# A change to a kernel

A Trainium2 kernel in raw Bass for eight cores. Each change is traced through the code before it is run; then its result is given, and at the end why.

## The inputs

From the reference program:

~~~python
D_MODEL = 1024
BATCH = 8
SEQ = 4096
DEPTH = 1
HEAD_DIM = 64
A_HEADS = D_MODEL // (2 * HEAD_DIM)
A_KV_HEADS = max(1, A_HEADS // 4)
A_WINDOW = 128
B_HEADS = D_MODEL // (2 * HEAD_DIM)
B_PATTERNS = ((128, 1), (512, 4), (2048, 16))
BLOCK = 128
ROPE_THETA = 10000.0
EPS = 1e-6
NEG = -1e30
A_WIDTH = A_HEADS * HEAD_DIM
A_KV_WIDTH = A_KV_HEADS * HEAD_DIM
B_WIDTH = B_HEADS * HEAD_DIM
MIX_WIDTH = A_WIDTH + B_WIDTH
IN_SPLITS = (A_WIDTH, A_KV_WIDTH, A_KV_WIDTH, A_WIDTH, B_WIDTH, B_WIDTH, B_WIDTH, B_WIDTH)
IN_WIDTH = sum(IN_SPLITS)
def setup_inputs(seed: int = 0) -> dict:
    key = jax.random.key(seed)
    ks = jax.random.split(key, 10)
    f32 = jnp.float32
    x = jax.random.normal(ks[0], (BATCH, SEQ, D_MODEL), f32)
    norm_gain = 1.0 + 0.1 * jax.random.normal(ks[1], (DEPTH, D_MODEL), f32)
    w_in = jax.random.normal(ks[2], (DEPTH, D_MODEL, IN_WIDTH), f32) * D_MODEL ** -0.5
    q_norm_a = 1.0 + 0.1 * jax.random.normal(ks[3], (DEPTH, HEAD_DIM), f32)
    k_norm_a = 1.0 + 0.1 * jax.random.normal(ks[4], (DEPTH, HEAD_DIM), f32)
    sinks_a = 0.5 * jax.random.normal(ks[5], (DEPTH, A_HEADS), f32)
    q_norm_b = 1.0 + 0.1 * jax.random.normal(ks[6], (DEPTH, HEAD_DIM), f32)
    k_norm_b = 1.0 + 0.1 * jax.random.normal(ks[7], (DEPTH, HEAD_DIM), f32)
    w_out = jax.random.normal(ks[8], (DEPTH, MIX_WIDTH, D_MODEL), f32) * MIX_WIDTH ** -0.5
    return {"x": x, "norm_gain": norm_gain, "w_in": w_in,
            "q_norm_a": q_norm_a, "k_norm_a": k_norm_a, "sinks_a": sinks_a,
            "q_norm_b": q_norm_b, "k_norm_b": k_norm_b, "w_out": w_out}
~~~

## The kernel

This version passes the check below. Parts that the changes do not touch are left out, as marked.

~~~python
import math
import numpy as np
import ml_dtypes
import concourse.bass as bass
import concourse.mybir as mybir
from collections import namedtuple
from contextlib import ExitStack
from concourse.bass_utils import run_bass_kernel_spmd
F32 = mybir.dt.float32
BF16 = mybir.dt.bfloat16
AF = mybir.ActivationFunctionType
ALU = mybir.AluOpType
S = 4096
D = 1024
E_IN = 3328
NCORES = 8
EPS = 1e-6
TB = 512
NTB = S // TB
NR, NA, NJJ = 4, 4, 32
C_QA, C_KA, C_VA, C_GA, C_QB, C_KB, C_VB, C_GB = 0, 512, 640, 768, 1280, 1792, 2304, 2816
QK = ([(C_QA + 128 * i, 0, "q", i) for i in range(4)] + [(C_KA, 1, "k", 0)]
      + [(C_QB + 128 * i, 2, "q", 4 + i) for i in range(4)]
      + [(C_KB + 128 * i, 3, "k", 1 + i) for i in range(4)])
NQK = len(QK)
GATE = [C_GA + 128 * i for i in range(4)] + [C_GB + 128 * i for i in range(4)]
# ... lines 27 to 45 stand in the diff
    sinT = dt("sinT", [128, S], F32, "ExternalInput")
    masks = dt("masks", [NMASK, 128, 2, 512], BF16, "ExternalInput")
    ident = dt("ident", [128, 128], BF16, "ExternalInput")
    bones = dt("bones", [128, 128], BF16, "ExternalInput")
    rmat = dt("rmat", [128, 128], BF16, "ExternalInput")
    out = dt("out", [S, D], F32, "ExternalOutput")
    QTs = dt("QTs", [8, 128, S], BF16, "Internal")
    KTs = dt("KTs", [5, 128, S], BF16, "Internal")
    GTs = dt("GTs", [8, 128, S], BF16, "Internal")
    Vs = dt("Vs", [S, 5, 128], BF16, "Internal")
    MTs = dt("MTs", [8, 128, S], BF16, "Internal")
    with ExitStack() as ctx:
        sem = lambda n: ctx.enter_context(nc.semaphore(n))
        sems = lambda n, k: [sem(f"{n}{i}") for i in range(k)]
# ... lines 60 to 66 stand in the diff
                                   Vs=Vs, MTs=MTs))
        output(nc, sem, sems, dict(x=x, MTs=MTs, out=out), wo16, d_wo)
    return nc
def project(nc, sem, sems, T, ident_sb, wo16, d_wo, d_const):
    with ExitStack() as c1:
# ... lines 72 to 120 stand in the diff
                e.wait_ge(s_vb, n * 4 + i + 1)
            elif kind == "va":
                e.wait_ge(s_va, n * 4 + i + 1)
            else:
                e.wait_ge(s_g16, n * 8 + i + 1)
        def tensor(e):
            def transposes(k):
                e.wait_ge(s_xs16, k + 1)
                if k == 0:
                    e.wait_ge(d_const, 5 * 16)
                if k >= 1:
                    e.wait_ge(s_xsT, k)
                for c in range(8):
                    i = e.transpose(out=tr_ps[:, c, :], in_=xs16[k % 4][:, c * 128:(c + 1) * 128], identity=ident_sb[:])
                i.then_inc(s_tr, 1)
            def project_fm(n, g, col):
# ... lines 137 to 143 stand in the diff
                i.then_inc(s_pj, 1)
            def norm_and_rotate(k):
                e.wait_ge(s_sq, k + 1)
                if k >= 2:
                    e.wait_ge(s_lnv, k - 1)
                e.matmul(ms_ps[k % 2][:], lhsT=bones_sb[:], rhs=sq16[k % NCH][:], start=True, stop=True).then_inc(s_ms, 1)
                e.wait_ge(s_qc, k + 1)
# ... lines 151 to 199 stand in the diff
                    e.wait_ge(d_const, 5 * 16)
                if k >= NCH:
                    e.wait_ge(s_ms, k - NCH + 1)
                e.activation(out=sq16[cs][:], in_=pj_ps[g % NPJ][:], func=AF.Square).then_inc(s_sq, 1)
                if k >= NCH:
                    e.wait_ge(s_rot, k - NCH + 1)
                gc = QK[i][1]
                e.activation(out=qc16[cs][:], in_=pj_ps[g % NPJ][:], func=AF.Identity,
                             scale=gv[:, gc:gc + 1]).then_inc(s_qc, 1)
            def inverse_norm(n, i):
                k = chain(n, i)
# ... lines 211 to 257 stand in the diff
                    e.wait_ge(d_cs[n % 2], 32 * (n // 2 + 1))
                if k >= NCH:
                    e.wait_ge(s_tc, k - NCH + 1)
                e.scalar_tensor_tensor(out=ta[cs][:], in0=pj_ps[g % NPJ][:], scalar=gv[:, gc:gc + 1], in1=cosb[n % 2][:],
                                       op0=ALU.mult, op1=ALU.mult).then_inc(s_ta, 1)
                e.wait_ge(s_rot, k + 1)
                e.tensor_tensor(out=tb[cs][:], in0=rot_ps[k % 2][:], in1=sinb[n % 2][:], op=ALU.mult).then_inc(s_tb, 1)
            def normalise(n, i):
# ... lines 266 to 367 stand in the diff
            block.vector(vector)
            block.gpsimd(gpsimd)
            block.sync(sync)
M_A1, M_B1, M_B4, M_B4F, M_B16, M_B16F = range(6)
NMASK = 6
LAG = 3
NWIN, NU = 2, 16
Job = namedtuple("Job", "u w c dil n r half mask col0 group first last")
Group = namedtuple("Group", "u w c kind n r last fin")
def make_jobs():
    jobs, groups = [], []
    for u in range(NU):
        w, c = u // 8, u % 8
        plans = []
        if c >= 4:
            for r in range(NR):
                plans.append(("res", 0, r, [(16, 0, r, h, M_B16, 0) for h in range(2)] if w else [(16, 0, r, 0, M_B16F, 0)]))
        for n in range(4 * w, 4 * w + 4):
            m1 = M_A1 if c < 4 else M_B1
            work = [(1, n, 0, h, m1, 128 if n == 0 and h == 0 else 0) for h in range(2)]
            if c >= 4:
                work += [(4, n, 0, h, M_B4, 0) for h in range(2)] if n else [(4, n, 0, 0, M_B4F, 0)]
            plans.append(("tok", n, 0, work))
        for kind, n, r, work in plans:
            for i, (dil, jn, jr, half, mask, col0) in enumerate(work):
                jobs.append(Job(u, w, c, dil, jn, jr, half, mask, col0, len(groups), i == 0, i == len(work) - 1))
            fin = sum(g.kind == "tok" for g in groups)
            groups.append(Group(u, w, c, kind, n, r, len(jobs) - 1, fin))
    return jobs, groups
JOBS, GROUPS_OUT = make_jobs()
NJ = len(JOBS)
ENDS = {g.last: i for i, g in enumerate(GROUPS_OUT)}
NFIN = sum(g.kind == "tok" for g in GROUPS_OUT)
UEND = [1 + max(k for k, j in enumerate(JOBS) if j.u == u) for u in range(NU)]
FEND = [4 * (u + 1) for u in range(NU)]
def attend(nc, sem, sems, T):
    with ExitStack() as c2:
        sb = lambda n, s, d: c2.enter_context(nc.sbuf_tensor(n, s, d))
        ps = lambda n, s, d: c2.enter_context(nc.psum_tensor(n, s, d))
        NP, W = 6, S // NWIN
# ... lines 408 to 418 left out
        tot = [sb(f"tot{i}", [128, 2, TB], F32) for i in range(2)]
        Rt = [sb(f"Rt{i}", [128, TB], F32) for i in range(2)]
        M1 = [sb(f"M1_{i}", [128, TB], F32) for i in range(2)]
        Mx = [sb(f"Mx{i}", [128, TB], BF16) for i in range(2)]
        st_ps = [ps(f"st_ps{i}", [128, 2, 512], F32) for i in range(2)]
        ol_ps = [ps(f"ol_ps{i}", [128, 2, 512], F32) for i in range(2)]
        d_c2 = sem("d_c2")
        d_q, d_k, d_g, d_mx = sems("d_q", 2), sems("d_k", 2), sems("d_g", 2), sems("d_mx", 2)
        d_v1, d_v4, d_v16 = sems("d_v1", 2), sems("d_v4", 2), sems("d_v16", 2)
        s_sink, s_ones = sem("s_sink"), sem("s_ones")
        s_st, s_exp, s_mask, s_pv = sem("s_st"), sem("s_exp"), sem("s_mask"), sem("s_pv")
        s_read = sem("s_read")
        s_ln, s_rec, s_m1, s_mg = sem("s_ln"), sem("s_rec"), sem("s_m1"), sem("s_mg")
        def b_groups(g):
            return sum(G.c >= 4 for G in GROUPS_OUT[:g])
# ... lines 434 to 440 left out
        def tensor(e):
            def scores(k):
                J = JOBS[k]
                sl, st = J.u % 2, st_ps[k % 2]
                if k == 0 or JOBS[k - 1].u != J.u:
                    e.wait_ge(d_k[sl], 16 * sum(2 if v % 8 < 4 else 1 for v in range(sl, J.u + 1, 2)))
# ... lines 447 to 449 left out
                tokens = lambda t: t.rearrange("p (n q j) -> p n q j", q=16, j=NJJ)
                quarter = lambda t: t.rearrange("p (n r i) -> p n r i", r=NR, i=128)
                def qk(t0, queries, col, width):
                    for h in range(2):
                        p = slice(64 * h, 64 * h + 64)
                        i = e.matmul(st[:, h, col:col + width], lhsT=Kc[sl][p, t0:t0 + 127 * J.dil + 1:J.dil],
# ... lines 456 to 458 left out
                if J.dil == 1:
                    def run(kb, qb, m, col):
                        return qk(TB * J.n + 128 * kb, lambda t: tokens(t)[:, nq, :, 8 * qb:8 * (qb + m)], col, 128 * m)
# ... lines 462 to 466 left out
                elif J.dil == 4:
                    def res(n, r, col):
                        return qk(TB * n + r, lambda t: quarter(t)[:, nq, r, :], col, 128)
                    if J.mask == M_B4F:
                        for r in range(NR):
# ... lines 472 to 487 left out
            def values(k):
# ... lines 489 to 492 left out
                if J.dil == 16 and first_of_unit:
                    e.wait_ge(d_v16[sl], 256 * sum(v % 8 >= 4 for v in range(sl, J.u + 1, 2)))
                if J.dil == 1 and J.half == 0 and J.n == 4 * J.w:
                    e.wait_ge(d_v1[sl], 16 * (J.u // 2 + 1))
                if J.dil == 4 and J.half == 0 and J.n == 4 * J.w:
                    e.wait_ge(d_v4[sl], 64 * sum(v % 8 >= 4 for v in range(sl, J.u + 1, 2)))
# ... lines 499 to 556 left out
        def scalar(e):
            e.wait_ge(d_c2, 32)
            e.activation(out=sinkb[:], in_=sinkb[:], func=AF.Exp).then_inc(s_sink, 1)
            e.wait_ge(s_sink, 1)
            def exponentials(k):
# ... lines 562 to 565 left out
                e.activation(out=Pb[k % NP][:, :, J.col0:], in_=st_ps[k % 2][:, :, J.col0:], func=AF.Exp).then_inc(s_exp, 1)
            def reciprocal(g):
                G = GROUPS_OUT[g]
# ... lines 569 to 571 left out
                if G.c < 4:
                    e.wait_ge(s_pv, G.last + 1)
                    e.activation(out=Rt[f % 2][:], in_=ol_ps[g % 2][:, 1, :], func=AF.Ln,
                                 bias=sinkb[:, G.c:G.c + 1]).then_inc(s_ln, 1)
                else:
                    e.wait_ge(s_read, b_groups(g + 1))
                    e.activation(out=Rt[f % 2][:], in_=tot[f % 2][:, 1, :], func=AF.Ln).then_inc(s_ln, 1)
                e.wait_ge(s_ln, f + 1)
                e.activation(out=Rt[f % 2][:], in_=Rt[f % 2][:], func=AF.Exp, scale=-1.0).then_inc(s_rec, 1)
# ... lines 581 to 589 left out
        def vector(e):
            def mask(k):
# ... lines 592 to 595 left out
                e.tensor_tensor(out=Pb[k % NP][:, :, J.col0:], in0=Pb[k % NP][:, :, J.col0:],
                                in1=mask_sb[:, J.mask, :, J.col0:], op=ALU.mult).then_inc(s_mask, 1)
            def keep_residues(g):
                G = GROUPS_OUT[g]
# ... lines 600 to 602 left out
                dst = acc[G.u % 2][:].rearrange("p t (n r i) -> p t n r i", r=NR, i=128)[:, :, :, G.r, :]
                src = ol_ps[g % 2][:].rearrange("p t (n i) -> p t n i", i=128)
                e.tensor_copy(out=dst, in_=src).then_inc(s_read, 1)
            def add_residues(g):
                G = GROUPS_OUT[g]
# ... lines 608 to 612 left out
                e.tensor_tensor(out=tot[f % 2][:], in0=ol_ps[g % 2][:], in1=acc[G.u % 2][:, :, TB * nq:TB * nq + TB],
                                op=ALU.add).then_inc(s_read, 1)
            def divide(g):
                G = GROUPS_OUT[g]
# ... lines 617 to 621 left out
                e.tensor_tensor(out=M1[f % 2][:], in0=num, in1=Rt[f % 2][:], op=ALU.mult).then_inc(s_m1, 1)
# ... lines 623 to 636 left out
        def gpsimd(e):
            e.memset(ones_sb[:], 1.0).then_inc(s_ones, 1)
            for G in GROUPS_OUT:
# ... lines 640 to 646 left out
                e.tensor_tensor(out=Mx[b][:], in0=M1[b][:], in1=Gc[G.u % 2][:, TB * nq:TB * nq + TB], op=ALU.mult).then_inc(s_mg, 1)
                e.wait_ge(s_mg, f + 1)
                e.dma_start(out=T["MTs"][G.c][:, TB * G.n:TB * G.n + TB], in_=Mx[b][:]).then_inc(d_mx[b], 16)
            for b in range(2):
                e.wait_ge(d_mx[b], 16 * (NFIN // 2))
        def sync(e):
            e.dma_start(out=mask_sb[:], in_=T["masks"].rearrange("m p h f -> p m h f")).then_inc(d_c2, 16)
            e.dma_start(out=sinkb[:], in_=T["sinks_rep"]).then_inc(d_c2, 16)
            def load_keys_and_queries(u):
# ... lines 656 to 658 left out
                k0 = 0 if w == 0 or c >= 4 else W - TB
                ks = slice(k0, W * (w + 1))
                if c < 4:
                    src = T["KTs"][0][64 * (c // 2):64 * (c // 2) + 64, ks]
                    e.dma_start(out=Kc[sl][0:64, ks], in_=src).then_inc(d_k[sl], 16)
                    e.dma_start(out=Kc[sl][64:128, ks], in_=src).then_inc(d_k[sl], 16)
                else:
                    e.dma_start(out=Kc[sl][:, ks], in_=T["KTs"][c - 3][:, ks]).then_inc(d_k[sl], 16)
                e.dma_start(out=Qc[sl][:], in_=T["QTs"][c][:, W * w:W * w + W]).then_inc(d_q[sl], 16)
            def load_values(u):
# ... lines 669 to 677 left out
                e.dma_start(out=V1[sl][:, 17 - n1:, :],
                            in_=T["Vs"][t1:W * (w + 1), m, :].rearrange("(b i) e -> i b e", i=128)).then_inc(d_v1[sl], 16)
# ... lines 680 to 684 left out
            def load_gates(u):
                if u >= 2:
                    e.wait_ge(s_mg, FEND[u - 2])
                e.dma_start(out=Gc[u % 2][:], in_=T["GTs"][u % 8][:, W * (u // 8):W * (u // 8) + W]).then_inc(d_g[u % 2], 16)
# ... lines 689 to 698 left out
def output(nc, sem, sems, T, wo16, d_wo):
    with ExitStack() as c3:
        sb = lambda n, s, d: c3.enter_context(nc.sbuf_tensor(n, s, d))
        NX, NT = 4, 4 * NTB
        mt = [sb(f"mt{i}", [128, 8, TB], BF16) for i in range(2)]
        x3 = [sb(f"x3_{i}", [128, D], F32) for i in range(NX)]
        o3 = [sb(f"o3_{i}", [128, D], F32) for i in range(NX)]
        op_ps = [c3.enter_context(nc.psum_tensor(f"op_ps{i}", [128, D], F32)) for i in range(3)]
        d_mt, d_x3, d_o3 = sems("d_mt", 2), sems("d_x3", NX), sems("d_o3", NX)
        s_op, s_o3 = sem("s_op"), sem("s_o3")
        def tensor(e):
            e.wait_ge(d_wo, 16)
            for k in range(NT):
# ... lines 712 to 715 left out
                for half in range(2):
                    for cc in range(8):
                        i = e.matmul(pb[:, 512 * half:512 * half + 512], lhsT=mt[n % 2][:, cc, j * 128:(j + 1) * 128],
                                     rhs=wo16[:, cc, 512 * half:512 * half + 512], start=(cc == 0), stop=(cc == 7))
                i.then_inc(s_op, 1)
        def vector(e):
            for k in range(NT):
# ... lines 723 to 726 left out
                e.tensor_tensor(out=o3[k % NX][:], in0=op_ps[k % 3][:], in1=x3[k % NX][:], op=ALU.add).then_inc(s_o3, 1)
        def scalar(e):
            ov = T["out"].rearrange("(n j a r) d -> n r a j d", j=NJJ, a=NA, r=NR)
            for k in range(NT):
                e.wait_ge(s_o3, k + 1)
                for a in range(NA):
# ... lines 733 to 735 left out
        def sync(e):
            xv = T["x"].rearrange("(n j a r) d -> n r a j d", j=NJJ, a=NA, r=NR)
            mt_view = T["MTs"].rearrange("c p t -> p c t")
            def load_mt(n):
                if n >= 2:
                    e.wait_ge(s_op, 4 * (n - 1))
                e.dma_start(out=mt[n % 2][:], in_=mt_view[:, :, n * TB:(n + 1) * TB]).then_inc(d_mt[n % 2], 16)
            def load_x(k):
                if k >= NX:
                    e.wait_ge(s_o3, k - NX + 1)
                for a in range(NA):
                    e.dma_start(out=x3[k % NX][32 * a:32 * a + 32, :], in_=xv[k // 4][k % 4][a]).then_inc(d_x3[k % NX], 16)
            load_mt(0)
            for k in range(NX):
                load_x(k)
            for n in range(NTB):
                if n + 1 < NTB:
                    load_mt(n + 1)
                for j in range(4):
                    k = n * 4 + j
                    if k + NX < NT:
                        load_x(k + NX)
# ... lines 758 to 763 left out
def token_order():
    n, r, a, j = np.meshgrid(np.arange(NTB), np.arange(NR), np.arange(NA), np.arange(NJJ), indexing="ij")
    return (TB * n + 16 * j + 4 * a + r).reshape(-1)
def _consts():
    half = 32
    inv = (np.float32(10000.0) ** (-np.arange(half, dtype=np.float32) / np.float32(half))).astype(np.float32)
    pos = token_order().astype(np.float32)
    ang = (pos[:, None] * inv[None, :]).astype(np.float32)
    cos = np.cos(ang.astype(np.float64)).astype(np.float32)
    sin = np.sin(ang.astype(np.float64)).astype(np.float32)
    idx = np.arange(128) % 32
    cosT = np.ascontiguousarray(cos[:, idx].T)
    sinT = np.ascontiguousarray(sin[:, idx].T)
    bf = ml_dtypes.bfloat16
    tok = token_order().reshape(NTB, NR * NA, NJJ)
    runs = lambda n, b, m=1: tok[n, :, 8 * b:8 * (b + m)].reshape(-1)
    keys = lambda t0, dil=1: t0 + dil * np.arange(128)
    def seen(k, q, dil, reach):
        d = q[None, :] - k[:, None]
        return ((d >= 0) & (d <= reach * dil) & (d % dil == 0)).astype(np.float32)
    def row(reach):
        return np.concatenate([seen(keys(384), runs(1, 0), 1, reach), seen(keys(512), runs(1, 0, 2), 1, reach),
                               seen(keys(640), runs(1, 1), 1, reach)], axis=1)
    q4, q16 = tok[1].reshape(NR, -1)[0], tok[4:8, 0].reshape(-1)
    prev4, diag4 = seen(keys(0, 4), q4, 4, 128), seen(keys(512, 4), q4, 4, 128)
    prev16, diag16 = seen(keys(0, 16), q16, 16, 128), seen(keys(2048, 16), q16, 16, 128)
    tiles = {M_A1: row(127), M_B1: row(128), M_B4: np.concatenate([prev4, diag4] * 2, axis=1),
             M_B4F: np.concatenate([diag4] * 4, axis=1), M_B16: np.concatenate([prev16, diag16] * 2, axis=1),
             M_B16F: np.concatenate([diag16] * 4, axis=1)}
    masks = np.stack([np.stack([tiles[i], tiles[i]], axis=1) for i in range(NMASK)]).astype(bf)
    ident = np.eye(128, dtype=np.float32).astype(bf)
    head = np.arange(128) // 64
    bones = ((head[:, None] == head[None, :]).astype(np.float32) / 64.0).astype(bf)
    rmat = np.zeros((128, 128), np.float32)
    for do in range(128):
        h, d = do // 64, do % 64
        if d < 32:
            rmat[h * 64 + d + 32, do] = -1.0
        else:
            rmat[h * 64 + d - 32, do] = 1.0
    rmat = rmat.astype(bf)
    return dict(cosT=cosT, sinT=sinT, masks=masks, ident=ident, bones=bones, rmat=rmat)
def kernel(x, norm_gain, w_in, q_norm_a, k_norm_a, sinks_a, q_norm_b, k_norm_b, w_out):
    x = np.asarray(x, dtype=np.float32)
    if "nc" not in _NC_CACHE:
        _NC_CACHE["nc"] = build_nc()
# ... lines 810 to 820 stand in the diff
    return np.stack([np.asarray(r["out"], dtype=np.float32) for r in res.results], axis=0)
~~~

## The check

Each version is built for the chip and then run in the instruction-level simulator with its race detector on. The run must end, and the outputs must be finite and agree with the reference within bounds. A version can fail by a data race, a semaphore race, a deadlock, NaN or inf, wrong values, a read of memory that it has not written, or a refusal by the build. The simulator fills memory that was never written with NaN and refuses most reads of bytes that still belong to an earlier tile.

## Change 1, to the kernel above

~~~diff
--- before.py
+++ after.py
@@ -27,19 +27,25 @@
 WBLOCKS = [(0, 512), (512, 1024), (1280, 1792), (1792, 2304), (2304, 2816), (1024, 1280), (2816, 3328)]
 def wblock(col):
     return next(i for i, (a, b) in enumerate(WBLOCKS) if a <= col < b)
-GROUPS = [("qk", i) for i in range(NQK)]
-for _j in range(4):
-    GROUPS += [("vb", _j), ("va", _j)]
-GROUPS += [("gate", i) for i in range(8)]
-NG = len(GROUPS)
-XPREP_AT = {1: 0, 4: 1, 7: 2, 10: 3}
+V_AFTER = {2: 0, 5: 1, 8: 2, 12: 3}
+GROUPS = []
+for _n in range(NTB):
+    for _i in range(NQK):
+        GROUPS.append((_n, "qk", _i))
+        if _n and _i in V_AFTER:
+            GROUPS += [(_n, "vb", V_AFTER[_i]), (_n, "va", V_AFTER[_i])]
+    if _n == 0:
+        for _j in range(4):
+            GROUPS += [(_n, "vb", _j), (_n, "va", _j)]
+    GROUPS += [(_n, "gate", _i) for _i in range(8)]
+NG = len(GROUPS) // NTB
 def build_nc():
     nc = bass.Bass("TRN2", target_bir_lowering=False)
     dt = lambda name, shape, dtype, kind: nc.dram_tensor(name, shape, dtype, kind=kind).ap()
     x = dt("x", [S, D], F32, "ExternalInput")
     w_in = dt("w_in", [D, E_IN], F32, "ExternalInput")
     w_out = dt("w_out", [D, D], F32, "ExternalInput")
-    gain_b = dt("gain_b", [128, D], F32, "ExternalInput")
+    gain_pc = dt("gain_pc", [128, 8], F32, "ExternalInput")
     gvec = dt("gvec", [128, 4], F32, "ExternalInput")
     sinks_rep = dt("sinks_rep", [128, 4], F32, "ExternalInput")
     cosT = dt("cosT", [128, S], F32, "ExternalInput")
@@ -60,7 +66,7 @@
         ident_sb = ctx.enter_context(nc.sbuf_tensor("ident_sb", [128, 128], BF16))
         wo16 = ctx.enter_context(nc.sbuf_tensor("wo16", [128, 8, D], BF16))
         d_wo, d_const = sem("d_wo"), sem("d_const")
-        project(nc, sem, sems, dict(x=x, w_in=w_in, w_out=w_out, gain_b=gain_b, gvec=gvec, cosT=cosT, sinT=sinT,
+        project(nc, sem, sems, dict(x=x, w_in=w_in, w_out=w_out, gain_pc=gain_pc, gvec=gvec, cosT=cosT, sinT=sinT,
                                     ident=ident, bones=bones, rmat=rmat, QTs=QTs, KTs=KTs, GTs=GTs, Vs=Vs),
                 ident_sb, wo16, d_wo, d_const)
         attend(nc, sem, sems, dict(masks=masks, sinks_rep=sinks_rep, QTs=QTs, KTs=KTs, GTs=GTs,
@@ -72,49 +78,59 @@
         sb = lambda n, s, d: c1.enter_context(nc.sbuf_tensor(n, s, d))
         ps = lambda n, s, d: c1.enter_context(nc.psum_tensor(n, s, d))
         w16 = sb("w16", [128, 8, E_IN], BF16)
-        gainb = sb("gainb", [128, D], F32)
+        gain_sb = sb("gain_sb", [128, 8], F32)
         gv = sb("gv", [128, 4], F32)
         bones_sb = sb("bones_sb", [128, 128], BF16)
         rmat_sb = sb("rmat_sb", [128, 128], BF16)
-        NXT, NCH, NST, NPJ = 4, 4, 4, 3
+        NXT, NCH, NST, NPJ, NWS, NKP = 4, 4, 4, 3, 3, 2
+        wst = [sb(f"wst{i}", [128, 4, 512], F32) for i in range(NWS)]
         xt = [sb(f"xt{i}", [128, D], F32) for i in range(NXT)]
         xs16 = [sb(f"xs16_{i}", [128, D], BF16) for i in range(4)]
         junk16 = sb("junk16", [128, D], BF16)
         ss = sb("ss", [128, 32], F32)
-        lnss = sb("lnss", [128, 32], F32)
         rstd = sb("rstd", [128, 32], F32)
         xsT = [sb(f"xsT{i}", [128, 8, TB], BF16) for i in range(2)]
         cosb = [sb(f"cosb{i}", [128, TB], F32) for i in range(2)]
         sinb = [sb(f"sinb{i}", [128, TB], F32) for i in range(2)]
         sq16 = [sb(f"sq16_{i}", [128, TB], BF16) for i in range(NCH)]
         qc16 = [sb(f"qc16_{i}", [128, TB], BF16) for i in range(NCH)]
-        lnv = [sb(f"lnv{i}", [128, TB], F32) for i in range(NCH)]
         rinv = [sb(f"rinv{i}", [128, TB], F32) for i in range(NCH)]
         ta = [sb(f"ta{i}", [128, TB], F32) for i in range(NCH)]
         tb = [sb(f"tb{i}", [128, TB], F32) for i in range(NCH)]
         tc = [sb(f"tc{i}", [128, TB], F32) for i in range(NCH)]
         o16 = [sb(f"o16_{i}", [128, TB], BF16) for i in range(NST)]
+        kp16 = [sb(f"kp16_{i}", [128, TB], BF16) for i in range(NKP)]
         g16 = [sb(f"g16_{i}", [128, TB], BF16) for i in range(NST)]
         vst = [sb(f"vst{i}", [128, 5, 128], BF16) for i in range(2)]
         tr_ps = ps("tr_ps", [128, 8, 128], BF16)
         pj_ps = [ps(f"pj_ps{i}", [128, TB], F32) for i in range(NPJ)]
         ms_ps = [ps(f"ms_ps{i}", [128, TB], F32) for i in range(2)]
         rot_ps = [ps(f"rot_ps{i}", [128, TB], F32) for i in range(2)]
-        d_w = sems("d_w", 7)
+        d_ws = sems("d_ws", NWS)
         d_xt, d_cs = sems("d_xt", NXT), sems("d_cs", 2)
-        d_o16, d_g16, d_vst = sems("d_o16", NST), sems("d_g16", NST), sems("d_vst", 2)
-        s_ss, s_lnss, s_rstd, s_xs16 = sem("s_ss"), sem("s_lnss"), sem("s_rstd"), sem("s_xs16")
+        d_o16, d_kp, d_g16, d_vst = sems("d_o16", NST), sems("d_kp", NKP), sems("d_g16", NST), sems("d_vst", 2)
+        s_w = sem("s_w")
+        s_ss, s_ln, s_rs, s_xs16 = sem("s_ss"), sem("s_lnss"), sem("s_rstd"), sem("s_xs16")
         s_tr, s_xsT = sem("s_tr"), sem("s_xsT")
         s_pj, s_ms, s_rot = sem("s_pj"), sem("s_ms"), sem("s_rot")
         s_sq, s_qc, s_lnv, s_rinv = sem("s_sq"), sem("s_qc"), sem("s_lnv"), sem("s_rinv")
-        s_ta, s_tb, s_tc, s_o16 = sem("s_ta"), sem("s_tb"), sem("s_tc"), sem("s_o16")
+        s_ta, s_tb, s_tc, s_o16, s_kp = sem("s_ta"), sem("s_tb"), sem("s_tc"), sem("s_o16"), sem("s_kp")
         s_g16, s_vb, s_va = sem("s_g16"), sem("s_vb"), sem("s_va")
         def chain(n, i):
             return n * NQK + i
+        is_q = lambda k: QK[k % NQK][2] == "q"
+        qs_of_slot = lambda k: sum(is_q(x) for x in range(k % NST, k + 1, NST))
+        ks_upto = lambda k: sum(not is_q(x) for x in range(k + 1))
+        def wait_o16_free(e, k):
+            if k >= NST:
+                if is_q(k - NST):
+                    e.wait_ge(d_o16[k % NST], 16 * qs_of_slot(k - NST))
+                else:
+                    e.wait_ge(s_kp, ks_upto(k - NST))
         def wait_pj_free(e, g):
             if g < NPJ:
                 return
-            n, (kind, i) = (g - NPJ) // NG, GROUPS[(g - NPJ) % NG]
+            n, kind, i = GROUPS[g - NPJ]
             if kind == "qk":
                 e.wait_ge(s_ta, chain(n, i) + 1)
             elif kind == "vb":
@@ -137,7 +153,7 @@
                 wait_pj_free(e, g)
                 e.wait_ge(s_xsT, 4 * n + 4)
                 if n == 0:
-                    e.wait_ge(d_w[wblock(col)], 16)
+                    e.wait_ge(s_w, 2 * wblock(col) + 2)
                 for dc in range(8):
                     i = e.matmul(pj_ps[g % NPJ][:], lhsT=w16[:, dc, col:col + 128], rhs=xsT[n % 2][:, dc, :],
                                  start=(dc == 0), stop=(dc == 7))
@@ -151,49 +167,50 @@
                 if k >= 2:
                     e.wait_ge(s_tb, k - 1)
                 e.matmul(rot_ps[k % 2][:], lhsT=rmat_sb[:], rhs=qc16[k % NCH][:], start=True, stop=True).then_inc(s_rot, 1)
-            def project_v(n, j):
-                g = n * NG + NQK + 2 * j
-                for g, col, w in ((g, C_VB, 512), (g + 1, C_VA, 128)):
-                    wait_pj_free(e, g)
-                    if n == 0:
-                        e.wait_ge(d_w[wblock(col)], 16)
-                    for dc in range(8):
-                        i = e.matmul(pj_ps[g % NPJ][:, 0:w], lhsT=xsT[n % 2][:, dc, j * 128:(j + 1) * 128],
-                                     rhs=w16[:, dc, col:col + w], start=(dc == 0), stop=(dc == 7))
-                    i.then_inc(s_pj, 1)
+            def project_v(n, g, j, col, w):
+                wait_pj_free(e, g)
+                if n == 0:
+                    e.wait_ge(s_w, 2 * wblock(col) + 2)
+                for dc in range(8):
+                    i = e.matmul(pj_ps[g % NPJ][:, 0:w], lhsT=xsT[n % 2][:, dc, j * 128:(j + 1) * 128],
+                                 rhs=w16[:, dc, col:col + w], start=(dc == 0), stop=(dc == 7))
+                i.then_inc(s_pj, 1)
             for j in range(4):
                 transposes(j)
-            for n in range(NTB):
-                for i in range(NQK):
-                    project_fm(n, n * NG + i, QK[i][0])
+            for g, (n, kind, i) in enumerate(GROUPS):
+                if kind == "qk":
+                    project_fm(n, g, QK[i][0])
                     if i >= 1:
                         norm_and_rotate(chain(n, i - 1))
-                project_v(n, 0)
-                norm_and_rotate(chain(n, NQK - 1))
-                for j in range(1, 4):
-                    project_v(n, j)
-                for gi in range(8):
-                    project_fm(n, n * NG + NQK + 8 + gi, GATE[gi])
-                    if n + 1 < NTB and gi < 4:
-                        transposes(4 * (n + 1) + gi)
+                elif kind == "vb":
+                    project_v(n, g, i, C_VB, 512)
+                elif kind == "va":
+                    project_v(n, g, i, C_VA, 128)
+                else:
+                    if i == 0:
+                        norm_and_rotate(chain(n, NQK - 1))
+                    project_fm(n, g, GATE[i])
+                    if n + 1 < NTB and i < 4:
+                        transposes(4 * (n + 1) + i)
         def scalar(e):
-            def rms(k):
+            def squares(k):
                 e.wait_ge(d_xt[k % NXT], 64 * (k // NXT + 1))
                 if k >= 1:
                     e.wait_ge(s_ss, k)
                 e.activation(out=junk16[:], in_=xt[k % NXT][:], func=AF.Square, accum_out=ss[:, k:k + 1]).then_inc(s_ss, 1)
-                e.wait_ge(s_ss, k + 1)
-                e.activation(out=lnss[:, k:k + 1], in_=ss[:, k:k + 1], func=AF.Ln, scale=1.0 / D, bias=EPS).then_inc(s_lnss, 1)
-                e.wait_ge(s_lnss, k + 1)
-                e.activation(out=rstd[:, k:k + 1], in_=lnss[:, k:k + 1], func=AF.Exp, scale=-0.5).then_inc(s_rstd, 1)
+            def rms(k0, k1):
+                e.wait_ge(s_ss, k1)
+                e.activation(out=rstd[:, k0:k1], in_=ss[:, k0:k1], func=AF.Ln, scale=1.0 / D, bias=EPS).then_inc(s_ln, k1 - k0)
+                e.wait_ge(s_ln, k1)
+                e.activation(out=rstd[:, k0:k1], in_=rstd[:, k0:k1], func=AF.Exp, scale=-0.5).then_inc(s_rs, k1 - k0)
             def evict_xT(k):
                 e.wait_ge(s_tr, k + 1)
                 n, j = k // 4, k % 4
                 if n >= 2 and j == 0:
                     e.wait_ge(s_pj, (n - 1) * NG)
                 e.activation(out=xsT[n % 2][:, :, j * 128:(j + 1) * 128], in_=tr_ps[:], func=AF.Copy).then_inc(s_xsT, 1)
-            def square_and_copy(n, i):
-                k, g = chain(n, i), n * NG + i
+            def square_and_copy(n, g, i):
+                k = chain(n, i)
                 cs = k % NCH
                 e.wait_ge(s_pj, g + 1)
                 if k == 0:
@@ -211,47 +228,59 @@
                 cs = k % NCH
                 e.wait_ge(s_ms, k + 1)
                 if k >= NCH:
-                    e.wait_ge(s_rinv, k - NCH + 1)
-                e.activation(out=lnv[cs][:], in_=ms_ps[k % 2][:], func=AF.Ln, bias=EPS).then_inc(s_lnv, 1)
+                    e.wait_ge(s_o16, k - NCH + 1)
+                e.activation(out=rinv[cs][:], in_=ms_ps[k % 2][:], func=AF.Ln, bias=EPS).then_inc(s_lnv, 1)
                 e.wait_ge(s_lnv, k + 1)
-                if k >= NCH:
-                    e.wait_ge(s_o16, k - NCH + 1)
-                e.activation(out=rinv[cs][:], in_=lnv[cs][:], func=AF.Exp, scale=-0.5,
+                e.activation(out=rinv[cs][:], in_=rinv[cs][:], func=AF.Exp, scale=-0.5,
                              bias=(-math.log(8.0) if QK[i][2] == "q" else 0.0)).then_inc(s_rinv, 1)
-            def gate(n, gi):
-                g, s = n * NG + NQK + 8 + gi, gi % NST
+            def gate(n, g, gi):
+                s = gi % NST
                 e.wait_ge(s_pj, g + 1)
                 if n * 8 + gi >= NST:
                     e.wait_ge(d_g16[s], 16 * ((n * 8 + gi) // NST))
                 e.activation(out=g16[s][:], in_=pj_ps[g % NPJ][:], func=AF.Silu).then_inc(s_g16, 1)
             for j in range(4):
-                rms(j)
+                squares(j)
+                rms(j, j + 1)
             for j in range(4):
                 evict_xT(j)
-            for n in range(NTB):
-                for i in range(NQK):
-                    square_and_copy(n, i)
+            for j in range(4, 8):
+                squares(j)
+            for g, (n, kind, i) in enumerate(GROUPS):
+                if kind == "qk":
+                    if i == 0 and n + 1 < NTB:
+                        rms(4 * (n + 1), 4 * (n + 2))
+                    square_and_copy(n, g, i)
                     if i >= 2:
                         inverse_norm(n, i - 2)
-                    if n + 1 < NTB and i in XPREP_AT:
-                        rms(4 * (n + 1) + XPREP_AT[i])
-                inverse_norm(n, NQK - 2)
-                inverse_norm(n, NQK - 1)
-                for gi in range(8):
-                    gate(n, gi)
-                    if n + 1 < NTB and gi < 4:
-                        evict_xT(4 * (n + 1) + gi)
+                elif kind == "gate":
+                    if i == 0:
+                        inverse_norm(n, NQK - 2)
+                        inverse_norm(n, NQK - 1)
+                    gate(n, g, i)
+                    if n + 1 < NTB and i < 4:
+                        evict_xT(4 * (n + 1) + i)
+                    if n + 2 < NTB and i >= 4:
+                        squares(4 * (n + 2) + i - 4)
         def vector(e):
+            def scale_weights(h):
+                c0, c1_ = WBLOCKS[h // 2]
+                if h == 0:
+                    e.wait_ge(d_const, 5 * 16)
+                e.wait_ge(d_ws[h % NWS], 16 * (h // NWS + 1))
+                for x in range(4):
+                    dc = 4 * (h % 2) + x
+                    i = e.tensor_scalar(out=w16[:, dc, c0:c1_], in0=wst[h % NWS][:, x, 0:c1_ - c0],
+                                        scalar1=gain_sb[:, dc:dc + 1], scalar2=None, op0=ALU.mult)
+                i.then_inc(s_w, 1)
             def scale_x(k):
-                e.wait_ge(s_rstd, k + 1)
-                if k == 0:
-                    e.wait_ge(d_const, 5 * 16)
+                e.wait_ge(s_rs, k + 1)
                 if k >= 4:
                     e.wait_ge(s_tr, k - 3)
-                e.scalar_tensor_tensor(out=xs16[k % 4][:], in0=xt[k % NXT][:], scalar=rstd[:, k:k + 1], in1=gainb[:],
-                                       op0=ALU.mult, op1=ALU.mult).then_inc(s_xs16, 1)
-            def rotate(n, i):
-                k, g = chain(n, i), n * NG + i
+                e.tensor_scalar(out=xs16[k % 4][:], in0=xt[k % NXT][:], scalar1=rstd[:, k:k + 1], scalar2=None,
+                                op0=ALU.mult).then_inc(s_xs16, 1)
+            def rotate(n, g, i):
+                k = chain(n, i)
                 cs, gc = k % NCH, QK[i][1]
                 e.wait_ge(s_qc, k + 1)
                 if i == 0:
@@ -266,102 +295,142 @@
                 k = chain(n, i)
                 e.wait_ge(s_tc, k + 1)
                 e.wait_ge(s_rinv, k + 1)
-                if k >= NST:
-                    e.wait_ge(d_o16[k % NST], 16 * (k // NST))
-                if QK[i][2] == "q":
-                    e.tensor_tensor(out=o16[k % NST][:], in0=tc[k % NCH][:], in1=rinv[k % NCH][:],
-                                    op=ALU.mult).then_inc(s_o16, 1)
-                else:
-                    to = o16[k % NST][:].rearrange("p (j a r) -> p r a j", a=NA, r=NR)
-                    src = lambda t: t.rearrange("p (r a j) -> p r a j", a=NA, r=NR)
-                    e.tensor_tensor(out=to, in0=src(tc[k % NCH][:]), in1=src(rinv[k % NCH][:]),
-                                    op=ALU.mult).then_inc(s_o16, 1)
-            def copy_v(n, j):
-                k, g = n * 4 + j, n * NG + NQK + 2 * j
+                wait_o16_free(e, k)
+                e.tensor_tensor(out=o16[k % NST][:], in0=tc[k % NCH][:], in1=rinv[k % NCH][:],
+                                op=ALU.mult).then_inc(s_o16, 1)
+            def copy_vb(n, g, j):
+                k = n * 4 + j
                 e.wait_ge(s_pj, g + 1)
                 if k >= 2:
-                    e.wait_ge(d_vst[k % 2], 64 * (k // 2))
+                    e.wait_ge(d_vst[k % 2], 16 * (k // 2))
                 e.tensor_copy(out=vst[k % 2][:, 1:5, :], in_=pj_ps[g % NPJ][:].rearrange("p (m e) -> p m e", m=4)).then_inc(s_vb, 1)
-                e.wait_ge(s_pj, g + 2)
-                e.tensor_copy(out=vst[k % 2][:, 0, :], in_=pj_ps[(g + 1) % NPJ][:, 0:128]).then_inc(s_va, 1)
+            def copy_va(n, g, j):
+                e.wait_ge(s_pj, g + 1)
+                e.tensor_copy(out=vst[j % 2][:, 0, :], in_=pj_ps[g % NPJ][:, 0:128]).then_inc(s_va, 1)
             for j in range(4):
                 scale_x(j)
-            for n in range(NTB):
-                for i in range(NQK):
-                    if i >= 1:
-                        rotate(n, i - 1)
+            for h in range(4):
+                scale_weights(h)
+            weights_at = {3: (4, 5), 6: (6, 7), 9: (8, 9), 11: (10, 11, 12, 13)}
+            for g, (n, kind, i) in enumerate(GROUPS):
+                if kind == "qk":
+                    rotate(n, g, i)
                     if i >= 2:
                         normalise(n, i - 2)
-                    if n + 1 < NTB and i in XPREP_AT:
-                        scale_x(4 * (n + 1) + XPREP_AT[i])
-                copy_v(n, 0)
-                rotate(n, NQK - 1)
-                copy_v(n, 1)
-                normalise(n, NQK - 2)
-                copy_v(n, 2)
-                normalise(n, NQK - 1)
-                copy_v(n, 3)
+                    if n == 0:
+                        for h in weights_at.get(i, ()):
+                            scale_weights(h)
+                    if n + 1 < NTB and i in (1, 3, 5, 7):
+                        scale_x(4 * (n + 1) + i // 2)
+                    if i == NQK - 1:
+                        normalise(n, NQK - 2)
+                elif kind == "vb":
+                    copy_vb(n, g, i)
+                elif kind == "va":
+                    copy_va(n, g, i)
+                elif i == 0:
+                    normalise(n, NQK - 1)
         def gpsimd(e):
             w_view = T["w_in"].rearrange("(c p) e -> p c e", p=128)
-            for bi, (c0, c1_) in enumerate(WBLOCKS):
-                e.dma_start(out=w16[:, :, c0:c1_], in_=w_view[:, :, c0:c1_]).then_inc(d_w[bi], 16)
-            e.dma_start(out=wo16[:], in_=T["w_out"].rearrange("(c p) e -> p c e", p=128)).then_inc(d_wo, 16)
-            for k in range(NTB * NQK):
+            def load_weights(h):
+                c0, c1_ = WBLOCKS[h // 2]
+                if h >= NWS:
+                    e.wait_ge(s_w, h - NWS + 1)
+                e.dma_start(out=wst[h % NWS][:, :, 0:c1_ - c0], in_=w_view[:, 4 * (h % 2):4 * (h % 2) + 4, c0:c1_]).then_inc(d_ws[h % NWS], 16)
+            def add(k):
                 cs = k % NCH
                 e.wait_ge(s_ta, k + 1)
                 e.wait_ge(s_tb, k + 1)
                 if k >= NCH:
                     e.wait_ge(s_o16, k - NCH + 1)
                 e.tensor_tensor(out=tc[cs][:], in0=ta[cs][:], in1=tb[cs][:], op=ALU.add).then_inc(s_tc, 1)
+            def to_token_order(k):
+                x = ks_upto(k) - 1
+                e.wait_ge(s_o16, k + 1)
+                if x >= NKP:
+                    e.wait_ge(d_kp[x % NKP], 16 * (x // NKP))
+                e.tensor_copy(out=kp16[x % NKP][:].rearrange("p (j a r) -> p r a j", a=NA, r=NR),
+                              in_=o16[k % NST][:].rearrange("p (r a j) -> p r a j", a=NA, r=NR)).then_inc(s_kp, 1)
+            e.wait_ge(d_xt[3], 64)
+            for h in range(7):
+                load_weights(h)
+            weights_at = {3: (7, 8), 6: (9, 10), 9: (11, 12), 11: (13,)}
+            for k in range(NTB * NQK + 3):
+                if k < NTB * NQK:
+                    add(k)
+                for h in weights_at.get(k, ()):
+                    load_weights(h)
+                if k >= 3 and not is_q(k - 3):
+                    to_token_order(k - 3)
+                if k == NQK:
+                    e.dma_start(out=wo16[:], in_=T["w_out"].rearrange("(c p) e -> p c e", p=128)).then_inc(d_wo, 16)
         def sync(e):
-            for dst, src in ((ident_sb, "ident"), (gainb, "gain_b"), (gv, "gvec"), (bones_sb, "bones"), (rmat_sb, "rmat")):
-                e.dma_start(out=dst[:], in_=T[src]).then_inc(d_const, 16)
             xv = T["x"].rearrange("(n j a r) d -> n r a j d", j=NJJ, a=NA, r=NR)
-            def load(n):
-                for j in range(4):
-                    k = n * 4 + j
-                    if k >= NXT:
-                        e.wait_ge(s_xs16, k - NXT + 1)
-                    for a in range(NA):
-                        e.dma_start(out=xt[k % NXT][32 * a:32 * a + 32, :], in_=xv[n][j][a]).then_inc(d_xt[k % NXT], 16)
-                    if j == 0:
-                        if n >= 2:
-                            e.wait_ge(s_tb, (n - 1) * NQK)
-                        e.dma_start(out=cosb[n % 2][:], in_=T["cosT"][:, n * TB:(n + 1) * TB]).then_inc(d_cs[n % 2], 16)
-                        e.dma_start(out=sinb[n % 2][:], in_=T["sinT"][:, n * TB:(n + 1) * TB]).then_inc(d_cs[n % 2], 16)
+            vv = T["Vs"].rearrange("(n j a r) m e -> n r a j m e", j=NJJ, a=NA, r=NR)
+            def load_x(k):
+                if k >= NXT:
+                    e.wait_ge(s_xs16, k - NXT + 1)
+                for a in range(NA):
+                    e.dma_start(out=xt[k % NXT][32 * a:32 * a + 32, :], in_=xv[k // 4][k % 4][a]).then_inc(d_xt[k % NXT], 16)
+            def load_tables(n):
+                if n >= 2:
+                    e.wait_ge(s_tb, (n - 1) * NQK)
+                e.dma_start(out=cosb[n % 2][:], in_=T["cosT"][:, n * TB:(n + 1) * TB]).then_inc(d_cs[n % 2], 16)
+                e.dma_start(out=sinb[n % 2][:], in_=T["sinT"][:, n * TB:(n + 1) * TB]).then_inc(d_cs[n % 2], 16)
             def store_qk(n, i):
                 k = chain(n, i)
-                dst = (T["QTs"] if QK[i][2] == "q" else T["KTs"])[QK[i][3]]
-                e.wait_ge(s_o16, k + 1)
-                e.dma_start(out=dst[:, n * TB:(n + 1) * TB], in_=o16[k % NST][:]).then_inc(d_o16[k % NST], 16)
-            vv = T["Vs"].rearrange("(n j a r) m e -> n r a j m e", j=NJJ, a=NA, r=NR)
+                cols = slice(n * TB, (n + 1) * TB)
+                if is_q(k):
+                    e.wait_ge(s_o16, k + 1)
+                    e.dma_start(out=T["QTs"][QK[i][3]][:, cols], in_=o16[k % NST][:]).then_inc(d_o16[k % NST], 16)
+                else:
+                    x = ks_upto(k) - 1
+                    e.wait_ge(s_kp, x + 1)
+                    e.dma_start(out=T["KTs"][QK[i][3]][:, cols], in_=kp16[x % NKP][:]).then_inc(d_kp[x % NKP], 16)
             def store_v(n, j):
                 k = n * 4 + j
                 e.wait_ge(s_vb, k + 1)
                 e.wait_ge(s_va, k + 1)
-                for a in range(NA):
-                    e.dma_start(out=vv[n][j][a], in_=vst[k % 2][32 * a:32 * a + 32]).then_inc(d_vst[k % 2], 16)
-            load(0)
-            for n in range(NTB):
-                if n + 1 < NTB:
-                    load(n + 1)
-                for i in range(NQK - 2):
-                    store_qk(n, i)
-                store_v(n, 0)
-                store_v(n, 1)
-                store_qk(n, NQK - 2)
-                store_v(n, 2)
-                store_qk(n, NQK - 1)
-                store_v(n, 3)
-                for gi in range(8):
-                    s = gi % NST
-                    e.wait_ge(s_g16, n * 8 + gi + 1)
-                    e.dma_start(out=T["GTs"][gi][:, n * TB:(n + 1) * TB], in_=g16[s][:]).then_inc(d_g16[s], 16)
+                e.dma_start(out=vv[n][j], in_=vst[k % 2][:]).then_inc(d_vst[k % 2], 16)
+            def store_gate(n, gi):
+                s = gi % NST
+                e.wait_ge(s_g16, n * 8 + gi + 1)
+                e.dma_start(out=T["GTs"][gi][:, n * TB:(n + 1) * TB], in_=g16[s][:]).then_inc(d_g16[s], 16)
+            for k in range(4):
+                load_x(k)
+            for dst, src in ((ident_sb, "ident"), (gain_sb, "gain_pc"), (gv, "gvec"), (bones_sb, "bones"), (rmat_sb, "rmat")):
+                e.dma_start(out=dst[:], in_=T[src]).then_inc(d_const, 16)
+            load_tables(0)
+            for k in range(4, 8):
+                load_x(k)
+            for n, kind, i in GROUPS:
+                if kind == "qk":
+                    if i == 0 and n + 1 < NTB:
+                        load_tables(n + 1)
+                    if i >= 4:
+                        store_qk(n, i - 4)
+                    if n + 2 < NTB and i in (3, 5, 7, 9):
+                        load_x(4 * (n + 2) + (i - 3) // 2)
+                elif kind == "va":
+                    store_v(n, i)
+                elif kind == "gate":
+                    if i == 0:
+                        for x in range(NQK - 4, NQK - 1):
+                            store_qk(n, x)
+                    if i == 1:
+                        store_qk(n, NQK - 1)
+                    if i >= 1:
+                        store_gate(n, i - 1)
+                    if i == 7:
+                        store_gate(n, 7)
+            nks = ks_upto(NTB * NQK - 1)
             for s in range(NST):
-                e.wait_ge(d_o16[s], 16 * (NTB * NQK // NST))
+                e.wait_ge(d_o16[s], 16 * sum(is_q(x) for x in range(s, NTB * NQK, NST)))
                 e.wait_ge(d_g16[s], 16 * (NTB * 8 // NST))
+            for s in range(NKP):
+                e.wait_ge(d_kp[s], 16 * ((nks - s + NKP - 1) // NKP))
             for s in range(2):
-                e.wait_ge(d_vst[s], 64 * NTB * 2)
+                e.wait_ge(d_vst[s], 16 * NTB * 2)
         with nc.Block() as block:
             block.tensor(tensor)
             block.scalar(scalar)
@@ -810,11 +879,11 @@
     nc = _NC_CACHE["nc"]
     cst = _consts()
     f32 = lambda a: np.ascontiguousarray(np.asarray(a, dtype=np.float32))
-    gain_b = np.ascontiguousarray(np.broadcast_to(f32(norm_gain).reshape(1, D), (128, D)))
+    gain_pc = np.ascontiguousarray(f32(norm_gain).reshape(8, 128).T)
     gvec = np.stack([np.tile(f32(q_norm_a).reshape(64), 2), np.tile(f32(k_norm_a).reshape(64), 2),
                      np.tile(f32(q_norm_b).reshape(64), 2), np.tile(f32(k_norm_b).reshape(64), 2)], axis=1)
     sinks_rep = np.ascontiguousarray(np.repeat(f32(sinks_a).reshape(4, 2).T, 64, axis=0))
-    common = dict(w_in=f32(w_in).reshape(D, E_IN), w_out=f32(w_out).reshape(D, D), gain_b=gain_b,
+    common = dict(w_in=f32(w_in).reshape(D, E_IN), w_out=f32(w_out).reshape(D, D), gain_pc=gain_pc,
                   gvec=np.ascontiguousarray(gvec), sinks_rep=sinks_rep, **cst)
     in_maps = [dict(x=np.ascontiguousarray(x[i]), **common) for i in range(NCORES)]
     res = run_bass_kernel_spmd(nc, in_maps, core_ids=list(range(NCORES)))
~~~

### Trace

1. The diff, in its order.
 - GROUPS becomes a flat list over all blocks, and V_AFTER places the vb/va pairs. `gain_b` becomes `gain_pc` [128, 8].
 - SBUF: `gainb`, `lnss` and `lnv` go; `gain_sb`, `wst` (3 slots) and `kp16` (2 slots) come.
 - Semaphores: `d_w` goes; `d_ws`, `s_w`, `d_kp` and `s_kp` come.
 - `wait_o16_free` is added, and `wait_pj_free` indexes the flat list.
 - Tensor: weight waits move to `s_w`, `project_v` handles one group, and `norm_and_rotate` of the last chain moves to gate 0.
 - Scalar: `squares` is split from `rms`, and Ln/Exp run in place in `rstd` and `rinv`.
 - Vector: `scale_weights` is added, `rotate` is called at its own i, and `copy_v` is split in two.
 - GpSimd: f32 weight loads, `to_token_order`, and a later `wo16` load.
 - Sync: loads and stores are reordered, and `store_v` is one DMA per j. Host: `gain_pc`.

2. Space. Removed: 4096 + 128 + 8192 = 12416 bytes. Added: `wst` 3·4·512·4 = 24576, `kp16` 2048, `gain_sb` 32, in all 26656. The sum for this phase with `ident_sb` and `wo16` is w16 53248, wst 24576, xt 16384, xs16 8192, junk 2048, xsT 16384, tables 8192, sq16/qc16 8192, rinv/ta/tb/tc 32768, o16/kp16/g16/vst 12800, outer 16640 and about 800 small: near 200200. The Trainium skill's SBUF page gives about 208 KiB usable, 212992 bytes, so it fits by roughly 12 KiB.

3. Weights, first trips. Does the ring of three deadlock? GpSimd issues h = 0..6, with h = 3..6 waiting for `s_w` 1..4; Vector does h = 0..3 before its loop, so these pass. At k = 3 loads 7, 8 need `s_w` 5, 6, and Vector scales 4, 5 at i = 3 after `rotate`(3). Tensor needs `s_w` 6 for column 1280 at i = 5; `rotate`(3) needs only `norm_and_rotate`(3), issued after projection 4, whose block 1 needs `s_w` 4. At i = 6 h 6, 7 free loads 9, 10; at i = 9 h 8, 9 free 11, 12; at i = 11 h 10 frees load 13. Projections 9..12 need `s_w` 8, met after i = 6. This ring closes.

4. x preparation. `squares`(4..7) need load_x(4..7), which wait `s_xs16` 1..4, from scale_x(0..3) ahead of everything on Vector. `rms`(4, 8) runs at block 0, i = 0, with `s_ss` at 8; scale_x(4) at i = 1 has `s_rs` 8 and `s_tr` at least 1. load_x(8) waits `s_xs16` 5. Each edge points backward. The in-place Exp on `rstd` is ordered by `e.wait_ge(s_ln, k1)`. An increment of 4 on one ACTIVATE is unusual; the skill's overview says compute semaphores go by 1, and the printed lines do not show whether the builder enforces that.

5. Output slots. `normalise`(8) reuses slot 0 after K chain 4: `s_kp` >= 1, from `to_token_order`(4) at GpSimd step 7, whose `s_o16` >= 5 comes at Vector i = 6. `normalise`(9) needs `d_o16[1]` >= 32, from stores 1 and 5; Sync issues store 5 at i = 9. Reuse is covered by the reader's own semaphore in both cases.

6. Block 1 and later, where V is interleaved. Order there: qk2, vb0, va0, qk3. Vector's `rotate`(2) waits for rotation 2, which Tensor issues after projection 3. Relative to the block, qk2 is group 2, vb0 3, va0 4, qk3 5. Group 5 needs the slot of group 2, released by `s_ta`; in `rotate` the `.then_inc(s_ta, 1)` precedes `e.wait_ge(s_rot, k + 1)`. So projection 3 proceeds, then rotation 2. At the end of such a block qk12, vb3, va3 need only the slots of qk9... more exactly, see step 7 for the slot distances.

7. Correction to the distance in step 6: with three slots, vb3 takes the slot of qk10 and va3 that of qk11, both released by `s_ta`. Then gate 0 on Tensor runs `norm_and_rotate(chain(n, NQK - 1))` before `project_fm`. No copy of vb3 or va3 is needed ahead of that rotation, so later blocks close.

8. Block 0 is different: `if _n == 0:` appends all four pairs after qk12. Group numbers: qk12 = 12, vb0 = 13, va0 = 14, vb1 = 15, va1 = 16, vb2 = 17, va2 = 18, vb3 = 19, va3 = 20, gate 0 = 21. Does Tensor reach gate 0 without a V copy? Group 13 needs qk10's slot and group 14 qk11's, both `s_ta`. Group 15 needs qk12: `s_ta` >= 13, given by the first half of `rotate`(12). Group 16 calls `wait_pj_free(e, 16)`, which reads GROUPS[13] = (0, "vb", 0) and waits `e.wait_ge(s_vb, n * 4 + i + 1)`, that is `s_vb` >= 1.

9. Who raises `s_vb` to 1? Only `copy_vb`(0) on Vector, reached at group 13. Before it, at group 12, Vector runs `rotate(n, g, i)` with k = 12, which contains `e.wait_ge(s_rot, k + 1)`, so `s_rot` >= 13. `s_rot` is raised once per `norm_and_rotate`. Tensor's qk branch calls it for i - 1, so at qk12 it reaches chain 11 and `s_rot` = 12. Chain 12 is called only in the gate branch at `i == 0`, after group 20.

10. Can the cycle be broken? Tensor stands at group 16 waiting for `s_vb` 1; Vector stands in `rotate`(12) waiting for `s_rot` 13; the rotation sits behind group 16 in Tensor's stream. Waits are in stream order, and no other engine increments `s_vb` or `s_rot`. The old order placed `norm_and_rotate(chain(n, NQK - 1))` right after `project_v(n, 0)`, and Vector ran `copy_v(n, 0)` before `rotate(n, NQK - 1)`; both orders are gone. Scalar's work is not needed to show the circle.

11. Remaining places. `store_v` pairs a [4, 32, 5, 128] DRAM view with a [128, 5, 128] tile of equal element count; no printed line tells whether the builder wants equal shapes. `copy_va` relies on `copy_vb`'s `d_vst` wait just ahead of it, with 16 per store now, consistent with the final 16·NTB·2.

12. Forecast. The circle in block 0 between Tensor's group 16 and Vector's `rotate`(12) is independent of timing and stands on printed lines. The build questions on increment 4 and the DMA shapes are only possible. The run is expected to stop in the first block.

Verdict before the run: it deadlocks (chance of passing: 3 in 100).

### Result

The version deadlocked.

~~~text
DeadlockException: Deadlock detected!
simulate(): machine quiescent with 5 timeline(s) still parked — deadlock:
  Core 0: DVE waits for PE, PE waits for DVE.
  Core 0: DVE is stuck at I-4885 (EventSemaphore, just before kernel.py:293): s_rot (Sem132) is 12 and must be >= 13. PE I-379 (Matmult, kernel.py:169) would add 1, but comes 55 instructions after I-324, where PE is stuck; 91 more instructions would add to it.
  Core 0: PE is stuck at I-324 (EventSemaphore, just before kernel.py:175): s_vb (Sem143) is 0 and must be >= 1. DVE I-4896 (TensorCopy, kernel.py:306) would add 1, but comes 11 instructions after I-4885, where DVE is stuck; 31 more instructions would add to it.
  Core 0: PL is stuck at I-6030 (EventSemaphore, just before kernel.py:346): s_tb (Sem138) is 12 and must be >= 13. DVE I-4886 (TensorTensor, kernel.py:293) would add 1, but comes 1 instruction after I-4885, where DVE is stuck; 91 more instructions would add to it.
  Core 0: ACT is stuck at I-3435 (EventSemaphore, just before kernel.py:232): s_ms (Sem131) is 12 and must be >= 13. PE I-376 (Matmult, kernel.py:165) would add 1, but comes 52 instructions after I-324, where PE is stuck; 91 more instructions would add to it.
  Core 0: SP is stuck at I-6599 (EventSemaphore, just before kernel.py:394): s_vb (Sem143) is 0 and must be >= 1. DVE I-4896 (TensorCopy, kernel.py:306) would add 1, but comes 11 instructions after I-4885, where DVE is stuck; 31 more instructions would add to it.
~~~

## Trying a fix

Steps 9 and 10 found it: PE waits for `s_vb` 1 and DVE for `s_rot` 13. Rotation 12 must precede group 16. The same slip recurs: GpSimd's `add`(13) precedes `to_token_order`(10), while Sync needs `s_kp` 3 before `store_gate`(0). Each block must finish its own K chains.

~~~diff
--- before.py
+++ after.py
@@ -187,7 +187,7 @@
                 elif kind == "va":
                     project_v(n, g, i, C_VA, 128)
+                    if i == (3 if n else 0):
+                        norm_and_rotate(chain(n, NQK - 1))
                 else:
-                    if i == 0:
-                        norm_and_rotate(chain(n, NQK - 1))
                     project_fm(n, g, GATE[i])
                     if n + 1 < NTB and i < 4:
@@ -356,11 +356,13 @@
                 load_weights(h)
             weights_at = {3: (7, 8), 6: (9, 10), 9: (11, 12), 11: (13,)}
-            for k in range(NTB * NQK + 3):
-                if k < NTB * NQK:
-                    add(k)
+            for k in range(NTB * NQK):
+                add(k)
                 for h in weights_at.get(k, ()):
                     load_weights(h)
-                if k >= 3 and not is_q(k - 3):
+                if k % NQK >= 3 and not is_q(k - 3):
                     to_token_order(k - 3)
+                if k % NQK == NQK - 1:
+                    for x in range(k - 2, k + 1):
+                        to_token_order(x)
                 if k == NQK:
                     e.dma_start(out=wo16[:], in_=T["w_out"].rearrange("(c p) e -> p c e", p=128)).then_inc(d_wo, 16)
~~~

Rotation 12 now follows va0 in block 0 and va3 later, before any wait for a later V copy. K chains 10 to 12 no longer wait for the next block's `add`, which needed Scalar past gate 4 and so Sync's `store_gate`(0). Counts stay at 104 rotations and 40 K copies; space is unchanged. Chain 12's copy waits for the store of chain 10, which Sync issues at gate 0, so no circle appears. Unseen races or values in phases never reached remain the risk. Chance of passing: 86 in 100.

The patched version passed the check.

The run confirms that the version with both hunks ends without a race and with values in bounds; it was not run on a chip. The Tensor hunk cures the reported circle. The GpSimd hunk was not tested alone, so its need is not proven by a run. "Each block must finish its own K chains" is too strong: Sync could store the gates before those K chains. The order changed too: the last three K copies of a block now come before the next block's first `add`, where they had stood behind `add`s of that block.

## Why change 1 failed

The rule is from the code: each engine's stream keeps its order, so a wait holds back everything placed behind it. Before the change Tensor issued the last rotation right after `project_v(n, 0)`, ahead of any wait for a V copy.

The second circle (not run alone) obeys the same rule. Sync's `store_qk` of chain 10 waits for `to_token_order(10)`, which stands behind `add(13)`. That needs `s_ta` and `s_tb` from `rotate` of block 1's first chain, and so Scalar's `square_and_copy` behind gate 4, which waits for the store of gate 0. Sync issues that store after chain 10's. Before the change Vector's `normalise` put K into token order itself, and `store_qk` waited for `s_o16` alone.

A chip would hang too: the Trainium skill's debugging page lists unsatisfiable semaphore waits as a kernel-level cause.

The trace in hindsight. Steps 8 to 10 decided it, and their counts recount correctly. Step 7's "so later blocks close" is false as a general conclusion: it holds for the V slots alone, since the second circle, through `to_token_order` of a block's chain 10, stands in every block but the last (not run alone). Step 6's unfinished "qk9" is put right in step 7. The runs settle the open doubts: the increment of 4 was accepted, since Scalar got past `rms(4, 8)`, and the DMA of step 11 was built; the patched version keeps both and passes. The trace did not examine GpSimd's late `to_token_order` of chain 10, which the patched version moves ahead of the next block's `add`.

To carry over. When work is moved later in one engine's stream, list every wait placed ahead of its new position there, and check that no engine that must satisfy one of them is itself waiting, directly or through other engines, for the moved work. Do this for the block with the unusual order as well as the regular ones, and across the border between blocks.
